# A change to a kernel

A Trainium2 kernel in Tile. Each change is traced through the code before it is run; then its result is given, and at the end why.

## The inputs

From the reference program:

~~~python
D_MODEL = 1024
BATCH = 1
SEQ = 1024
DEPTH = 1
DEC_BATCH = 8
DEC_SEQ = 1
PAST_LEN = 8192
PAGE_SIZE = 128
D_MIX = D_MODEL
GROUP_W = D_MIX // 4
S5_CH = 16
S5_GROUPS = GROUP_W // S5_CH
S5_P = 64
SSD_HEADDIM = 64
SSD_HEADS = GROUP_W // SSD_HEADDIM
SSD_NGROUPS = 2
SSD_N = 64
SSD_CONV = 4
SSD_XBC = GROUP_W + 2 * SSD_NGROUPS * SSD_N
SSD_CHUNK = 64
HG_EXPAND = 64
HG_HEADS = GROUP_W // HG_EXPAND
HG_DV = GROUP_W // HG_HEADS
LB_FLOOR = 1e-30
GLA_HEADS = 4
GLA_DK = GROUP_W // 2 // GLA_HEADS
GLA_DV = GROUP_W // GLA_HEADS
GLA_RANK = 16
GLA_TAU = 16.0
VEC_CHUNK = 32
D_FF = 4 * D_MODEL
EPS = 1e-6
SPLITS = (GROUP_W,
          GROUP_W, SSD_XBC, SSD_HEADS,
          HG_HEADS * HG_EXPAND, HG_HEADS * HG_EXPAND, HG_HEADS * HG_DV, GROUP_W,
          GLA_HEADS * GLA_DK, GLA_HEADS * GLA_DK, GLA_HEADS * GLA_DV, GROUP_W, GLA_RANK)
N_IN = sum(SPLITS)
SPLIT_POINTS = tuple(int(v) for v in np.cumsum(SPLITS)[:-1])
_first_inputs = setup_inputs
~~~

The reference program's inputs, by name, type and shape:

~~~text
x_prompt: float32 [1, 1024, 1024]
x_sample: float32 [8, 1, 1024]
state_s5_re: float32 [1, 8, 16, 64]
state_s5_im: float32 [1, 8, 16, 64]
state_ssd_conv: float32 [1, 8, 3, 512]
state_ssd: float32 [1, 8, 4, 64, 64]
state_hgrn: float32 [1, 8, 4, 64, 64]
state_gla: float32 [1, 8, 4, 32, 64]
norm_mix_g: float32 [1, 1024]
w_in: float32 [1, 1024, 2836]
s5_lam_re: float32 [1, 16, 64]
s5_lam_im: float32 [1, 16, 64]
s5_log_dt: float32 [1, 16]
s5_b_re: float32 [1, 16, 64, 16]
s5_b_im: float32 [1, 16, 64, 16]
s5_c_re: float32 [1, 16, 16, 64]
s5_c_im: float32 [1, 16, 16, 64]
s5_d: float32 [1, 256]
s5_w_glu: float32 [1, 256, 256]
s5_b_glu: float32 [1, 256]
ssd_conv_w: float32 [1, 4, 512]
ssd_conv_b: float32 [1, 512]
ssd_dt_bias: float32 [1, 4]
ssd_a_log: float32 [1, 4]
ssd_d: float32 [1, 4]
ssd_norm_g: float32 [1, 256]
hg_lb_logits: float32 [1, 256]
hg_norm_g: float32 [1, 256]
gla_w_gk2: float32 [1, 16, 128]
gla_b_gk: float32 [1, 128]
gla_norm_g: float32 [1, 64]
w_out: float32 [1, 1024, 1024]
norm_mlp_g: float32 [1, 1024]
w_up: float32 [1, 1024, 4096]
w_down: float32 [1, 4096, 1024]
norm_final_g: float32 [1024]
~~~

## The kernel

This version passes the check below. Parts that the changes do not touch are left out, as marked.

~~~python
import math
from contextlib import ExitStack
import numpy as np
import concourse.bass as bass
import concourse.tile as tile
from concourse import mybir
F32 = mybir.dt.float32
F32R = mybir.dt.float32r
I32 = mybir.dt.int32
AF = mybir.ActivationFunctionType
OP = mybir.AluOpType
T = 1032
TP = 1024
NS = 8
HW = [512, 520]
H0 = [0, 512]
CK = [[(0, 512)], [(0, 260), (260, 520)]]
WM = 520
EPS = 1e-6
MAGIC = 12582912.0
IN_TILES = {
    'u0': 'u', 'u1': 'u',
# ... lines 23 to 27 left out
    'hg0': [(1796, 1924)], 'hg1': [(1924, 2052)],
    'gq0': [(2052, 2180)], 'gk0': [(2180, 2308)],
    'gv0': [(2308, 2436)], 'gv1': [(2436, 2564)],
    'gg0': [(2564, 2692)], 'gg1': [(2692, 2820)],
}
IN_ORDER = ['u0', 'u1', 'hi0', 'hi1', 'hf0', 'hf1', 'hq0', 'hq1', 'gk0', 'gq0', 'gv0', 'gv1',
            'x0', 'x1', 'x2', 'x3', 'hg0', 'hg1', 'gg0', 'gg1', 'z0', 'z1']
S5_PERM = np.arange(256).reshape(8, 2, 16).transpose(1, 2, 0).reshape(256)
def _layout(items):
    d, o = {}, 0
    for n, w in items:
        d[n] = (o, w)
        o += w
    return d, o
PRM, NPRM = _layout([('g1', 8), ('g2', 8), ('gf', 8), ('cw', 16), ('cb', 4), ('dtb', 4), ('alog', 4),
                     ('dsk', 2), ('sng', 2), ('lbl', 2), ('hng', 2), ('bgk', 1), ('gng', 1), ('wgk', 128)])
PS5, NPS5 = _layout([('lre', 8), ('lim', 8), ('ldt', 8), ('bglu', 2), ('Bre', 128), ('Bim', 128), ('Cre', 128),
                     ('Cim', 128), ('sd', 128), ('dsel', 16), ('iota', 128), ('wglu', 512)])
CST, NCST = _layout([('ident', 128), ('tri', 128), ('mneg', 128), ('bo64', 128), ('o256', 128),
                     ('ones', 128), ('id32', 32), ('sel2', 2), ('sel4', 4)])
def host_consts():
    c = np.zeros((128, NCST), np.float32)
    def put(n, v):
        o, w = CST[n]
        c[:, o:o + w] = v
    i = np.arange(128)
    put('ident', np.eye(128))
    put('tri', i[:, None] <= i[None, :])
    put('mneg', np.where(i[:, None] <= i[None, :], 0.0, -1e30))
    put('bo64', (i[:, None] // 64 == i[None, :] // 64) / 64.0)
    put('o256', 1.0 / 256)
    put('ones', 1.0)
    put('id32', i[:, None] % 32 == np.arange(32)[None, :])
    put('sel2', i[:, None] // 64 == np.arange(2)[None, :])
    put('sel4', i[:, None] // 32 == np.arange(4)[None, :])
    m = np.zeros((128, 5, 16), np.int32)
    j = i % 32
    for l in range(5):
        h = 1 << l
        blk = np.arange(16) // h
        m[:, l] = (j[:, None] // (2 * h) == blk[None, :]) & (j[:, None] % (2 * h) < h)
    return c, m.reshape(128, 80)
class Prio:
    def __init__(self, tc, off):
        self.tc, self.off = tc, off
    def __enter__(self):
        self.tc.cur_priority += self.off
    def __exit__(self, *a):
        self.tc.cur_priority -= self.off
MIX_ORDER = (0, 1, 4, 5, 6, 7, 2, 3)
R_PRIO, R_LOAD = -3000000, True
DL_AT = 4
W_BUFS = 3, 4, 4
L_BUFS = 4, 6, 6
W_AT, S_AT, C_AT, P_AT = (0, 1, 7), 2, 7, 7
def width(ap):
    return int(np.prod(ap.shape[1:]))
class Kern:
    def __init__(self, tc, ctx, I, O):
        self.tc, self.nc, self.ctx, self.I, self.O = tc, tc.nc, ctx, I, O
        self.uid = 0
        self.pe = self.lat = self.dlat = 0.0
    def first(self):
        return Prio(self.tc, -1000000)
    def n(self, s):
        self.uid += 1
        return f"{s}_{self.uid}"
    def b(self, shape, name='t'):
        pool, tag, nb = self.here[:3]
        return pool.tile([128] + list(shape), F32, tag='b' + tag, name=self.n(name), bufs=nb)
    def q8(self, shape, name='t'):
        pool, tag = self.here[:2]
        return pool.tile([128] + list(shape), F32, tag='q' + tag, name=self.n(name), bufs=2)
    def sm(self, shape, tag, dt=F32, bufs=1):
        return self.smp.tile([128] + list(shape), dt, tag=tag, name=self.n(tag), bufs=bufs)
    def px(self, name='px'):
        tags = self.here[3]
        tags.append(tags.pop(0))
        return self.ps.tile([128, 512], F32, tag=tags[0], name=self.n(name), bufs=2)
    def pm(self, name='pm'):
        return self.ps.tile([128, 512], F32, tag='pm', name=self.n(name), bufs=4)
    def prm(self, n):
        o, w = PRM[n]
        return self.PR[:, o:o + w]
    def p5(self, n):
        o, w = PS5[n]
        return self.P5[:, o:o + w]
    def cst(self, n):
        o, w = CST[n]
        return self.CS[:, o:o + w]
    def act(self, out, in_, f=AF.Copy, **k):
        self.lat += 250 + width(out) / 1.2
        return self.nc.scalar.activation(out, in_, f, **k)
    def dve(self, out):
        self.lat += 90 + width(out) / 0.96
    def tt(self, out, a, b_, op=OP.mult):
        self.dve(out)
        return self.nc.vector.tensor_tensor(out, a, b_, op)
    def ts(self, out, a, s1, s2=None, op0=OP.mult, op1=None):
        self.dve(out)
        if s2 is None:
            return self.nc.vector.tensor_scalar(out, a, s1, None, op0=op0)
        return self.nc.vector.tensor_scalar(out, a, s1, s2, op0=op0, op1=op1)
    def stt(self, out, a, s, b_, op0, op1):
        self.dve(out)
        return self.nc.vector.scalar_tensor_tensor(out, a, s, b_, op0=op0, op1=op1)
    def cp(self, out, a):
        self.dve(out)
        return self.nc.vector.tensor_copy(out, a)
    def after(self, inst, other):
        self.tc.add_manual_dep(inst.ins, other.ins.name, mybir.DependencyInfo(mybir.DependencyClass.NoSync, mybir.DependencyReason.DATA),
                               reason='order')
    def mm(self, out, l, r, start=True, stop=True, token=None, **k):
        n, m = width(r), width(l)
        if l.dtype == F32R:
            self.pe += n / 2.4
        elif m > 64:
            self.pe += 426 if n < 128 else 1.7 * n
        else:
            self.pe += max(80, 1.05 * n) if m > 32 else max(34, 0.58 * n)
        i = self.nc.tensor.matmul(out, l, r, start=start, stop=stop, **k)
        if token:
            self.tc.stamp_issue_order_token(i.ins, token)
        return i
    def dma(self, out, in_):
        self.dlat = 3200
        return self.nc.sync.dma_start(out, in_)
    def tr(self, out, in_, k=128, base=0):
        self.pe += 109
        o = CST['ident'][0]
        return self.nc.tensor.transpose(out, in_, self.CS[base:base + k, o + base:o + base + k])
    def split(self, hi, lo, x):
        self.act(hi, x)
        self.tt(lo, x, hi.bitcast(F32), OP.subtract)
    def mixed(self, hf, k, x):
        w = HW[hf]
        if 'dbg' in self.O:
            self.dma(self.O['dbg'][k, :, H0[hf]:H0[hf] + w], x[:, :w])
        if self.M[hf] is None:
            self.dma(self.MX[hf][k], x[:, :w])
            self.stored[hf].append(k)
        else:
            self.mix_split(hf, k, x)
    def mix_split(self, hf, k, x):
        M, w = self.M[hf], HW[hf]
        self.split(M[:, k, :w], M[:, 8 + k, :w], x[:, :w])
    def mix_load(self, hf, ks):
        w = HW[hf]
        for k in ks:
            x = self.mp.tile([128, WM], F32, tag='b', name=self.n('mx'), bufs=13)
            self.dma(x[:, :w], self.MX[hf][k])
            self.mix_split(hf, k, x)
    def wprep(self, src, off=-1000000, pool=None, pin=False):
        parts = []
        with Prio(self.tc, off):
            p, nr, nh, nl = (pool,) + L_BUFS if pool else (self.wp,) + W_BUFS
            for c in (slice(0, 512), slice(512, 1024)):
                raw = p.tile([128, 512], F32, tag='raw', name=self.n('raw'), bufs=nr)
                hi = p.tile([128, 512], F32R, tag='hi', name=self.n('hi'), bufs=nh)
                lo = p.tile([128, 512], F32R, tag='lo', name=self.n('lo'), bufs=nl)
                d = self.nc.sync.dma_start(raw, src[:, c])
                if pin:
                    self.tc.keep_in_program_order(d)
                self.split(hi, lo, raw)
                parts.append((hi, lo))
        return lambda k: (t[:, k % 4 * 128:k % 4 * 128 + 128] for t in parts[k // 4])
    def mm3(self, hf, ps, whi, wlo, xhi, xlo, start, stop):
        for a, (w, x) in enumerate(((whi, xhi), (whi, xlo), (wlo, xhi))):
            for p, (c0, c1) in zip(ps, CK[hf]):
                self.mm(p[:, :c1 - c0], w, x[:, c0:c1], start=start and a == 0, stop=stop and a == 2)
    def lnexp(self, inst, name='natural_log_exp_and_others'):
        p = self.nc.scalar.preload_act_table_set(name)
        self.after(p, inst)
        return p
    def rstd(self, out, ssq, newton=True, table=None):
        ln = self.act(out, ssq, AF.Ln, bias=self.epsb)
        if table:
            self.after(ln, table)
        self.act(out, out, AF.Exp, scale=-0.5)
        if newton:
            n = out.shape[-1]
            t = self.sp.tile([128, 512], F32, tag='nw', name=self.n('nw'), bufs=1)[:, :n]
            self.tt(t, out, out)
            self.stt(t, ssq, EPS, t, OP.add, OP.mult)
            self.ts(t, t, -0.5, 1.5, OP.mult, OP.add)
            self.last = self.tt(out, out, t)
    def aexp(self, out, x, w):
        g = lambda i: self.sm([w], f'ae{i}_{w}')
# ... lines 216 to 228 left out
    def drive(self, main, *strands):
        active = [[g, 0.0, None, [], here] for g, here in strands]
        main_ok, main_on, main_here = None, True, (None, None, None, ['px', 'py'])
        while main_on or active:
# ... lines 233 to 235 left out
            if a and (a[1] <= self.pe or not can):
# ... lines 237 to 248 left out
                a[1] = self.pe + self.wait()
                if isinstance(r, list):
                    a[3] = [[g, a[1], None, [], a[4]] for g in r]
                    active += a[3]
# ... lines 253 to 261 left out
    def wait(self):
        return self.lat * 1.5 + self.dlat + 400
    def need(self, hf, *names):
        return lambda: self.done[hf].issuperset(names)
    def setup(self):
        tc, nc, ctx = self.tc, self.nc, self.ctx
        pool = lambda n, **k: ctx.enter_context(tc.tile_pool(name=n, bufs=1, **k))
        self.cpool = pool("cp")
        self.wp = pool("wp")
        self.sp = pool("sp")
        self.hp = pool("hp")
        self.dp = pool("dp", space=bass.MemoryType.DRAM)
        self.ps = pool("ps", space=bass.MemoryType.PSUM)
        self.PR = self.cpool.tile([128, NPRM], F32, name='PR')
        self.CS = self.cpool.tile([128, NCST], F32, name='CS')
        self.MK = self.cpool.tile([128, 80], I32, name='MK')
        with Prio(tc, -4000000):
            nc.sync.dma_start(self.PR, self.I['prm'])
            self.wdl = self.cpool.tile([128, 8, 32], F32, name='wdl')
            nc.sync.dma_start(self.wdl, self.I['w_dl'])
            self.tt(self.wdl, self.wdl, self.prm('g1')[:, :, None].to_broadcast([128, 8, 32]))
        self.epsb = self.cpool.tile([128, 1], F32, name='epsb')
        nc.vector.memset(self.epsb, EPS)
        self.mean = self.cpool.tile([128, 128], F32, name='mean')
        nc.vector.memset(self.mean, 1.0 / 1024)
        self.PJ = [{n: self.dp.tile([64, 1024] if n in ('u0', 'u1') else [128, w], F32, name=f'pj{n}{h}') for n in IN_ORDER}
                   for h, w in enumerate(HW)]
        self.XD = [[self.dp.tile([128, w], F32, name=f'xd{h}{n}') for n in range(8)] for h, w in enumerate(HW)]
        self.MX = [[self.dp.tile([128, w], F32, name=f'mx{h}{n}') for n in range(8)] for h, w in enumerate(HW)]
        self.PJS = [self.dp.tile([128, NS], F32, name=f'pjs{s}') for s in range(2)]
        self.rpool = None
        self.steps = [None, None]
        self.stored, self.pdl, self.DL, self.dld = [[], []], [None, None], [None, None], [None, None]
        self.X, self.M, self.done = [None, None], [None, None], [set(), set()]
    def slab(self, name):
        return self.hp.tile([128, 16, WM], F32R, tag='H', name=self.n(name), bufs=1)
    def right(self, name):
        if self.rpool is not None:
            self.rpool.close()
        self.rpool = ExitStack()
        return self.rpool.enter_context(self.tc.tile_pool(name=name, bufs=1, reuse_waits='tile', side='right'))
    def slab_right(self, name):
        return self.right(name).tile([128, 16, WM], F32R, name=name)
    def rows(self, name):
        return self.hp.tile([128, WM], F32, tag='R', name=self.n(name), bufs=2)
    def load(self, out, in_):
        self.tc.keep_in_program_order(self.nc.sync.dma_start(out, in_))
    def early(self, k):
        if k in W_AT:
            self.W0.append(self.wprep(self.I['w_in'][W_AT.index(k)], 0, pin=True))
        if k == S_AT:
            self.load(self.P5[:, :24], self.I['ps5'][:, :24])
        if k == C_AT:
            self.load(self.CS, self.I['cst'])
        if k == P_AT:
            self.load(self.P5[:, 24:], self.I['ps5'][:, 24:])
            self.load(self.MK, self.I['msk'])
    def prep_x(self, hf):
# ... lines 320 to 322 left out
        for k in range(8):
            if hf:
                x, sq = (self.sp.tile([128, WM], F32, tag='io', name=self.n(n), bufs=4)[:, :w] for n in ('x', 'sq'))
            else:
                x, sq = (self.b([WM], n)[:, :w] for n in ('x', 'sq'))
            self.load(x, self.I['xT'][k, :, H0[hf]:H0[hf] + w])
            if hf == 0:
# ... lines 330 to 332 left out
            with Prio(self.tc, 0 if hf else 500000):
                self.sq_last = self.act(sq, x, AF.Square)
            self.stt(Hs[:, 8 + k, :w], x, g, Hs[:, k, :w].bitcast(F32), OP.mult, OP.subtract)
            if k == 0:
                dl = self.ps.tile([128, 512], F32, tag='py', name=self.n('dl'), bufs=2)
# ... lines 338 to 340 left out
            self.pdl[hf] = dl
            yield sq
    def spill_dl(self, hf, R):
        w, dl = HW[hf], self.smp.tile([128, 136], F32, name=f'dl{hf}')
        for j in range(4):
            r, c1 = slice(32 * j, 32 * j + 32), w if j == 3 else 128 * j + 128
            self.tt(dl[r, :c1 - 128 * j], self.pdl[hf][r, :c1 - 128 * j], R[r, 128 * j:c1])
        nc = self.nc
        self.DL[hf], self.dld[hf] = dl, self.dp.tile([128, 136], F32, name=f'dld{hf}')
        nc.gpsimd.dma_start(self.dld[hf][:, :128], dl[:, :128])
        if hf:
            nc.gpsimd.dma_start(self.dld[hf][96:112, 128:136], dl[96:112, 128:136])
        self.done[hf].add('dl')
    def sum_rows(self, hf, ps, x, start, stop):
        for p, (c0, c1) in zip(ps, CK[hf]):
            self.mm(p[:, :c1 - c0], self.mean, x[:, c0:c1], start, stop)
    def row_factors(self, hf, ps, table=None):
        R = self.rows('R')
        for p, (c0, c1) in zip(ps, CK[hf]):
            self.rstd(R[:, c0:c1], p[:, :c1 - c0], table=table)
        return R
    def square_factors(self, hf, ssq, last):
        table = self.lnexp(last)
        ps = [self.px() for _ in CK[hf]]
        self.sum_rows(hf, ps, ssq, True, True)
        with self.first():
            return self.row_factors(hf, ps, table)
    def product(self, hf, wt, Hs, ks=range(8)):
        ps = [self.pm() for _ in CK[hf]]
        w = HW[hf]
        for i, k in enumerate(ks):
            self.mm3(hf, ps, *wt(i), Hs[:, k, :w], Hs[:, 8 + k, :w], i == 0, i == 7)
            yield
        return [(p[:, :c1 - c0], c0, c1) for p, (c0, c1) in zip(ps, CK[hf])]
    def inproj(self, hf):
        Hs, pend = self.X[hf], []
        ssq = self.sp.tile([128, WM], F32, tag='ssq', name=self.n('ssq'), bufs=1) if hf == 0 else None
        pr = [self.ps.tile([128, 512], F32, tag='py', name='pr', bufs=2)] if hf == 0 else None
        for i, name in enumerate(IN_ORDER):
            if hf == 0 and 4 <= i < 12:
                with self.first():
                    sq = next(self.px1)
                    if i == 4:
                        self.cp(ssq, sq)
                    else:
                        self.tt(ssq, ssq, sq, OP.add)
            if hf == 0 and i == 16:
                ps = [self.pm() for _ in CK[1]]
# ... lines 389 to 394 left out
            if i == 1 and hf == 0:
                with Prio(self.tc, R_PRIO):
                    self.sum_rows(hf, pr, self.sq0, True, True)
                    self.R0 = self.row_factors(hf, pr, self.lnexp(self.sq_last) if R_LOAD else None)
                    self.R0_ins = self.last
                self.done[0].add('R0')
            if i == DL_AT and hf == 0:
                self.spill_dl(0, self.R0)
            pend.append((name, ps))
            if hf or i >= 2:
                for a in pend:
# ... lines 406 to 408 left out
    def spill(self, hf, R, name, ps):
        nc, w = self.nc, HW[hf]
        e = self.sp.tile([128, WM], F32, tag='io', name=self.n('ev'), bufs=4)
        if name in ('u0', 'u1'):
# ... lines 413 to 420 left out
            d = self.PJ[hf][name]
            nc.gpsimd.dma_start(bass.AP(tensor=d.tensor, offset=d.offset, ap=[[128, 128], [16384, 4], [1, 128]]),
                                e[:, :512].rearrange("p (j n) -> p j n", j=4))
            if hf:
                nc.gpsimd.dma_start(self.PJS[int(name[1])], e[:, 512:520])
        else:
            for p, c0, c1 in ps:
                self.tt(e[:, c0:c1], p, R[:, c0:c1])
            if name[:2] in ('hg', 'gg', 'z0', 'z1', 'hq'):
                self.act(e[:, :w], e[:, :w], AF.Silu)
            nc.gpsimd.dma_start(self.PJ[hf][name], e[:, :w])
        self.done[hf].add(name)
    def get(self, hf, name):
        t = self.b([WM], name)
        self.dma(t[:, :HW[hf]], self.PJ[hf][name])
        return t
    def s5_setup(self):
# ... lines 438 to 448 left out
        c1 = 6.28125
# ... lines 450 to 464 left out
        self.L = L = s5.tile([128, 2, 8, 5], F32, name='Lpow')
# ... lines 466 to 501 left out
        def cmul(ore, oim, a_re, a_im, b_re, b_im, t1, t2, neg_im=False):
            self.tt(t1, a_re, b_re)
            self.tt(t2, a_im, b_im)
            self.tt(ore, t1, t2, OP.subtract)
            self.tt(t1, a_re, b_im)
            self.tt(t2, a_im, b_re)
            if neg_im:
                self.stt(oim, t1, -1.0, t2, OP.mult, OP.subtract)
            else:
                self.tt(oim, t1, t2, OP.add)
# ... lines 512 to 515 left out
        W = self.q8([2, 8, 128], 'W')
        self.Q = s5.tile([128, 2, 8, 128], F32, name='Q')
        wr, wi = self.b([8, 4, 16], 'wr'), self.b([8, 4, 16], 'wi')
        for dst, p0, step, br, bi, neg in ((W, 3, -1, bb[:, 0], bb[:, 1], False), (self.Q, 1, 1, v3('Cre'), v3('Cim'), True)):
            nc.gpsimd.memset(dst, 0.0)
            for j in range(4):
                lr = self.L[:, 0, :, p0 + step * j][:, :, None].to_broadcast([128, 8, 16])
# ... lines 523 to 537 left out
        io = P('iota')[:, None, :].to_broadcast([128, 8, 128])
        ar_ = self.q8([2, 8, 128], 'ar')
        a, r = ar_[:, 0], ar_[:, 1]
        bcn = lambda x: x[:, :, None].to_broadcast([128, 8, 128])
# ... lines 542 to 551 left out
        self.sn, self.cs = s5.tile([128, 8, 128], F32, name='sn'), s5.tile([128, 8, 128], F32, name='cs')
        self.act(self.sn, a, AF.Sin, scale=2 * math.pi)
        self.act(r, a, AF.Sin, scale=math.pi)
        self.act(r, r, AF.Square)
        self.ts(self.cs, r, -2.0, 1.0, OP.mult, OP.add)
        a4 = g('v')
        self.m4 = s5.tile([128, 8], F32, name='m4')
        self.ts(a4, ar, 4.0)
        self.aexp(self.m4, a4, w)
        self.G = s5.tile([128, 2, 8, 128], F32, name='G')
# ... lines 562 to 578 left out
        Kd = self.dp.tile([2, 16, 8, 7, 16], F32, name='Kd')
        z = self.sm([2, 48], 's5z')
        nc.vector.memset(z, 0.0)
        self.nc.gpsimd.dma_start(bass.AP(tensor=Kd.tensor, offset=Kd.offset, ap=[[224, 128], [112, 2], [1, 48]]), z)
        for s in range(2):
            for j in range(4):
                r = slice(64 * s + 16 * j, 64 * s + 16 * j + 16)
                self.nc.gpsimd.dma_start(bass.AP(tensor=Kd.tensor, offset=Kd.offset + s * 14336 + (6 - j) * 16,
                                 ap=[[896, 16], [112, 8], [1, 16]]), kt[r])
        self.TT = s5.tile([128, 8, 128], F32, name='TT')
        nc.gpsimd.memset(self.TT, 0.0)
        for s in range(2):
            for j in range(4):
                r = slice(64 * s + 16 * j, 64 * s + 16 * j + 16)
                self.nc.gpsimd.dma_start(self.TT[r, :, 64 * s:64 * s + 64],
                         bass.AP(tensor=Kd.tensor, offset=Kd.offset + s * 14336 + (3 - j) * 16,
                                 ap=[[896, 16], [112, 8], [1, 64]]))
        self.hc = s5.tile([128, 2, 8], F32, name='hc')
        self.hl = s5.tile([128, 2, 8], F32, name='hl')
        nc.vector.memset(self.hl, 0.0)
        nc.vector.memset(self.hc, 0.0)
    def s5(self, hf):
        nc = self.nc
        ns = 8 * hf
        N = 128 + ns
        yd = self.dp.tile([128, 8, N], F32, name=f'yd{hf}')
        yield self.need(hf, 'u0', 'u1')
        U = self.q8([8, 128 + 2 * ns], 'U')
        if hf:
            nc.gpsimd.memset(U[:, :, 0:8], 0.0)
            nc.gpsimd.memset(U[:, :, 136:144], 0.0)
        for s in range(2):
            self.dma(U[64 * s:64 * s + 64, :, ns:ns + 128], self.PJ[hf][f'u{s}'].rearrange("p (g n) -> p g n", g=8))
# ... lines 612 to 618 left out
        Y = self.q8([8, N], 'Y')
        for q in range(2):
# ... lines 621 to 625 left out
            for g0 in (0, 2):
                pr, pi = self.px(), self.px()
                for k in range(2):
                    for ri, p in enumerate((pr, pi)):
                        self.mm(p[:, k * N:k * N + N], self.G[:, ri, 4 * q + g0 + k], u[:, g0 + k, ns:ns + N])
                vr, vi = (p[:, :2 * N].rearrange("p (g n) -> p g n", g=2) for p in (pr, pi))
# ... lines 632 to 708 left out
        for s in range(2):
# ... lines 710 to 715 left out
            self.act(z[:, :w], z[:, :w], AF.Gelu_apprx_tanh)
            zt.append(z)
        self.lat += 3500
        yield
# ... lines 720 to 733 left out
    def vtok(self, v):
        V = self.b([4, 128], 'V')
        p = self.px()
        for c in range(4):
            self.tr(p[:, c * 128:(c + 1) * 128], v[:, c * 128:(c + 1) * 128])
        self.act(V, p.rearrange("p (a b) -> p a b", a=4))
        return V
    def srows(self, vs):
        p = self.px()
        for i in range(2):
            self.tr(p[:8, i * 128:(i + 1) * 128], vs[i][:, 512:520])
        s = self.sm([256], 'srow')
        self.act(s[:8], p[:8, :256])
        return s
    def head_rows(self, out, rows):
        self.dma(bass.AP(tensor=out.tensor, offset=out.offset, ap=[[64, 8], [512, 4], [1, 64]]),
                 rows[:8].rearrange("p (h v) -> p h v", v=64))
    def gated(self, hf, nm, q, k, f, vn, Tp, H, sel, state, o_state, p_state, mixi, gn, gates):
        nc = self.nc
        KD = 128 // H
        w = HW[hf]
        vs = [self.get(hf, n) for n in vn]
        S = self.smp.tile([128, Tp, 5, 64], F32, tag=nm + 'S', name=self.n('S'))
# ... lines 757 to 761 left out
        Q = self.q8([Tp, H, 512], 'Q')
        nc.gpsimd.memset(Q, 0.0)
        yield
        V = [self.vtok(v) for v in vs]
        if hf:
            sv = self.dp.tile([4, 512], F32, name=nm + 'sv')
            self.head_rows(sv, self.srows(vs))
        pr = []
        for t in range(Tp):
            for s in range(H):
                r = slice(s * KD, s * KD + KD)
                self.tt(Q[r, t, s], q[t][r, :512], f[t][r, :512])
            pr.append(self.b([512], 'prod'))
            self.tt(pr[t], q[t][:, :512], k[t][:, :512])
        yield
# ... lines 777 to 782 left out
        D = self.b([16, 32], 'D')
        self.tt(D, self.cst('id32')[:, None, :].to_broadcast([128, 16, 32]), dg[:, :16, None].to_broadcast([128, 16, 32]))
        P = self.q8([16, 128], 'P')
        nc.gpsimd.memset(P, 0.0)
        F = [None] * Tp
        yield [self.levels(t, Tp, H, KD, Q, k[t], f[t], D, P, F) for t in range(Tp)]
# ... lines 789 to 792 left out
        for t in range(Tp):
            Kt.append(self.vtok(k[t]))
        yield
        kv = self.px('kv')
# ... lines 797 to 811 left out
        o = [self.b([WM], 'o') for _ in range(2)]
        for ot in range(2):
            po, tk = self.px('po'), self.n('bank')
            for c in range(4):
                first = not hf and c == 0
                for ph in range(1 if first else 2):
                    for s2 in range(2):
                        h = ot * 2 + s2
                        t, s = divmod(h, H)
                        out = po[64 * s2:64 * s2 + 64, c * 128:(c + 1) * 128]
                        if ph == 0:
                            self.mm(out, V[ot][:, c, s2 * 64:s2 * 64 + 64], P[:, (t * 4 + c) * H + s], True, first, tk)
                        else:
                            self.mm(out, S[:, t, c], Q[:, t, s, c * 128:(c + 1) * 128], False, True, tk)
            self.act(o[ot][:, :512], po)
        if hf:
            po = self.px('pos')
            sts, qbs = [], []
            for t in range(Tp):
# ... lines 831 to 835 left out
                qb = self.smp.tile([128, H, 8], F32, tag=nm + 'qb', name=self.n('qb'), bufs=Tp)
                nc.vector.memset(qb, 0.0)
                bc = lambda x: x[t][:, 512:520, None].to_broadcast([128, 8, 64])
                self.tt(st, st, bc(f))
                self.tt(vb, vb, bc(k))
                self.tt(st, st, vb, OP.add)
                self.dma(o_state[:, t], st)
                for s in range(H):
                    r = slice(s * KD, s * KD + KD)
                    self.cp(qb[r, s], q[t][r, 512:520])
                sts.append(st)
                qbs.append(qb)
            yield
            for t in range(Tp):
                out = po[64 * t:64 * t + 64, :8 * H].rearrange("p (s b) -> p s b", b=8)
                for b_ in range(8):
                    self.mm(out[:, :, b_], sts[t][:, b_], qbs[t][:, :, b_])
                for s in range(H):
                    h = t * H + s
                    self.act(o[h // 2][64 * (h % 2):64 * (h % 2) + 64, 512:520], po[64 * t:64 * t + 64, s * 8:s * 8 + 8])
        sq, rs = (self.q8([2, WM], n) for n in ('osq', 'ors'))
        for ot in range(2):
            last = self.act(sq[:, ot, :w], o[ot][:, :w], AF.Square)
        table = self.lnexp(last, 'natural_log')
        yield self.need(hf, *gates)
        for ot in range(2):
            for c0, c1 in CK[hf]:
                p = self.px()
                self.mm(p[:, :c1 - c0], self.cst('bo64'), sq[:, ot, c0:c1])
                self.after(self.act(rs[:, ot, c0:c1], p[:, :c1 - c0], AF.Ln, bias=self.epsb), table)
        self.act(rs[:, :, :w], rs[:, :, :w], AF.Exp, scale=-0.5)
        for ot in range(2):
            gt = self.get(hf, gates[ot])
            self.stt(gt[:, :w], o[ot][:, :w], gn[ot], gt[:, :w], OP.mult, OP.mult)
            self.tt(gt[:, :w], gt[:, :w], rs[:, ot, :w])
            self.mixed(hf, mixi + ot, gt)
    def levels(self, t, Tp, H, KD, Q, kt, ft, D, P, F):
        nc = self.nc
        K, Ff = kt[:, :512], ft[:, :512]
        Hc = 4 * H
        at = slice(t * Hc, (t + 1) * Hc)
        for l in range(7):
            m = 1 << l
            if l < 5:
                lv = self.px('lv')
                for c in range(4):
                    for b_ in range(4):
# ... lines 883 to 885 left out
                msk = self.MK[:, l * 16:(l + 1) * 16]
                nb = 16 // m
                ov = D[:, at].rearrange("p a (n w) -> p a n w", w=2 * m)[:, :, :, m:]
                mv = msk.rearrange("p (n w) -> p n w", w=m)[:, None].to_broadcast([128, Hc, nb, m])
                dv = lv[:, :Hc * 16].rearrange("p (a n w) -> p a n w", a=Hc, w=m)
                self.dve(dv)
# ... lines 892 to 914 left out
            nf = self.smp.tile([128, n2], F32, tag=f'F{l}', name=self.n('F'), bufs=2)
# ... lines 916 to 930 left out
    def hgrn_setup(self):
        lb, t = self.sm([2], 'lb'), self.sm([2], 'lbt')
        lg = self.prm('lbl')
        self.tt(t, lg, lg, OP.subtract)
        self.act(t, t, AF.Exp)
        self.nc.vector.reciprocal(lb, t)
        self.tt(t, t, lb)
        self.tt(lb, t, t, OP.subtract)
        self.lbf, self.ol = self.sm([2], 'lbf'), self.sm([2], 'lbo')
        self.ts(self.lbf, lb, 1e-30, None, OP.max)
        self.ts(self.ol, lb, -1.0, 1.0, OP.mult, OP.add)
    def hgrn(self, hf):
# ... lines 943 to 945 left out
        for i in range(2):
# ... lines 947 to 951 left out
            self.ts(sn[:, :w], sn[:, :w], self.ol[:, i:i + 1])
            f.append(sp)
            k.append(sn)
        q = [self.get(hf, f'hq{i}') for i in range(2)]
        yield from self.gated(hf, 'hg', q, k, f, ['hi0', 'hi1'], 2, 2, self.cst('sel2'), self.I['st_hg'], self.O['s_hg'], self.O['p_hg'],
                   4, [self.prm('hng')[:, i:i + 1] for i in range(2)], ['hg0', 'hg1'])
    def gla(self, hf):
# ... lines 959 to 967 left out
        for c0, c1 in CK[hf]:
            p = self.px()
            self.mm(p[:, :c1 - c0], self.prm('wgk')[:16], dl[:16, c0:c1])
            last = self.act(t1[:, c0:c1], p[:, :c1 - c0], AF.Abs, bias=bg)
            self.ts(al[:, c0:c1], p[:, :c1 - c0], bg, 0.0, OP.add, OP.min)
        self.after(self.act(t1[:, :w], t1[:, :w], AF.Exp, scale=-1.0), self.lnexp(last))
        self.act(t1[:, :w], t1[:, :w], AF.Ln, bias=1.0)
        self.tt(al[:, :w], al[:, :w], t1[:, :w], OP.subtract)
# ... lines 976 to 978 left out
        k = self.get(hf, 'gk0')
        yield from self.gated(hf, 'gl', [q], [k], [al], ['gv0', 'gv1'], 1, 4, self.cst('sel4'), self.I['st_gl'], self.O['s_gl'],
                   self.O['p_gl'], 6, [self.prm('gng')] * 2, ['gg0', 'gg1'])
    def ssd_setup(self):
        self.halo = self.smp.tile([128, 4, 3], F32, tag='halo', name='halo')
        self.nc.vector.memset(self.halo, 0.0)
        self.da = self.smp.tile([128, 4], F32, tag='da', name='da')
        self.aexp(self.da, self.prm('alog'), 4)
    def ssd_steps(self, hf):
# ... lines 988 to 992 left out
        W = 20
        g = lambda n: self.sm([W], 'dt' + n)
        x = g('x')
        nc.vector.memset(x, 0.0)
# ... lines 997 to 1020 left out
        p = self.px()
        self.mm(p[:, 0:16], self.cst('tri'), la[:, :16])
        self.mm(p[:, 64:80], self.cst('ones'), la[:, :16])
        cum, tot, wt = g('c'), g('o'), g('w')
        self.cp(cum[:, :16], p[:, 0:16])
# ... lines 1026 to 1030 left out
        for g_ in range(2):
# ... lines 1032 to 1038 left out
        cd = self.dp.tile([16, 128], F32, name=f'cd{hf}')
# ... lines 1040 to 1042 left out
    def ssd(self, hf):
# ... lines 1044 to 1052 left out
        xb = [self.b([3 + WM], 'xb') for _ in range(4)]
        for i, x in enumerate(xb):
            self.cp(x[:, 0:3], self.halo[:, i])
            self.dma(x[:, 3:3 + w], self.PJ[hf][f'x{i}'])
        for i, x in enumerate(xb):
            self.cp(self.halo[:, i], x[:, 512:515])
            a = self.b([WM], 'xa')
# ... lines 1060 to 1069 left out
            self.act(a[:, :w], a[:, :w], AF.Silu)
            xa.append(a)
        if hf:
            self.dma(self.O['p_cv'], self.halo)
            self.dma(self.O['s_cv'], xn)
        X, B, C = xa[:2], xa[2], xa[3]
        dt_, la, cum, wt, dec, cd = self.steps[hf]
        E = self.q8([16, 128], 'E')
        self.dma(E, bass.AP(tensor=cd.tensor, offset=cd.offset, ap=[[0, 128], [1, 2048]]))
        V, Vw = self.q8([2, 4, 256], 'V'), None
        V, Vw = V[:, 0], V[:, 1]
        for c0 in (0, 2):
# ... lines 1082 to 1090 left out
        S = self.smp.tile([128, 5, 2, 64], F32, tag='ssS', name=self.n('S'))
# ... lines 1092 to 1112 left out
        for g_ in range(2):
# ... lines 1114 to 1116 left out
        for j in range(16):
            self.stt(E[:, j], E[:, j], cum[:, j:j + 1], self.cst('mneg'), OP.subtract, OP.min)
        self.act(E, E, AF.Exp)
        yield
        Eg = E.rearrange("p (c g s) i -> p c g s i", g=2, s=2)
        for g_ in range(2):
# ... lines 1123 to 1132 left out
        for g_ in range(2):
# ... lines 1134 to 1144 left out
        if hf:
# ... lines 1146 to 1150 left out
            sd = self.dp.tile([4, 512], F32, name='ssdv')
            dd = self.dp.tile([2, 16], F32, name='ssdd')
# ... lines 1153 to 1169 left out
                                                               ap=[[0, 64], [1, 512]]))
                self.tt(st, st, db[:, :, s_:s_ + 1].to_broadcast([128, 8, 64]))
                self.tt(vb, vb, B[:, 512:520, None].to_broadcast([128, 8, 64]))
                self.tt(st, st, vb, OP.add)
                self.dma(self.O['s_ssd'][:, s_], st)
                yield
                out = pos[64 * s_:64 * s_ + 64, :16].rearrange("p (g b) -> p g b", b=8)
                for b_ in range(8):
                    self.mm(out[:, :, b_], st[:, b_], cb[:, :, b_])
            for g_ in range(2):
                self.act(y[g_][:, 512:520], pos[:, g_ * 8:g_ * 8 + 8])
        sq = []
        for g_ in range(2):
            z = self.get(hf, f'z{g_}') if hf else zs[g_]
            self.stt(y[g_][:, :w], X[g_][:, :w], self.prm('dsk')[:, g_:g_ + 1], y[g_][:, :w], OP.mult, OP.add)
            self.tt(y[g_][:, :w], y[g_][:, :w], z[:, :w])
            q = self.b([WM], 'ysq')
            last = self.act(q[:, :w], y[g_][:, :w], AF.Square)
            sq.append(q)
        table = self.lnexp(last, 'natural_log')
        yield
        rs = self.b([WM], 'yrs')
        for c0, c1 in CK[hf]:
            p = self.px()
            for g_ in range(2):
                self.mm(p[:, :c1 - c0], self.cst('o256'), sq[g_][:, c0:c1], g_ == 0, g_ == 1)
            self.rstd(rs[:, c0:c1], p[:, :c1 - c0], newton=False, table=table)
        for g_ in range(2):
            self.stt(y[g_][:, :w], y[g_][:, :w], self.prm('sng')[:, g_:g_ + 1], rs[:, :w], OP.mult, OP.mult)
            self.mixed(hf, 2 + g_, y[g_])
    def sumsq(self, hf, x, n, ssq, sq=None):
        w = HW[hf]
        if n == 0:
            last = self.act(ssq[:, :w], x, AF.Square)
        else:
            if sq is None:
                sq = self.sp.tile([128, WM], F32, tag='io', name=self.n('sq'), bufs=4)
            last = self.act(sq[:, :w], x, AF.Square)
            self.tt(ssq[:, :w], ssq[:, :w], sq[:, :w], OP.add)
        return last
    def outproj(self, hf):
        nc, w = self.nc, HW[hf]
        H2 = self.slab('h2')
        ssq = self.sp.tile([128, WM], F32, tag='ssq', name=self.n('ssq'), bufs=1)
        for n in range(8):
            wt = self.wprep(self.I['w_out'][n])
            x = self.sp.tile([128, WM], F32, tag='io', name=self.n('x2'), bufs=4)[:, :w]
            nc.sync.dma_start(x, self.I['xT'][n, :, H0[hf]:H0[hf] + w])
            ps = yield from self.product(hf, wt, self.M[hf], MIX_ORDER)
            with self.first():
# ... lines 1220 to 1224 left out
                self.sumsq(hf, x, n, ssq)
                nc.gpsimd.dma_start(self.XD[hf][n], x)
            if hf:
                self.finish(n)
        return H2, ssq
    def inverse_squares(self, hf, ssq):
        R = self.rows('R')
        ps = [self.px() for _ in CK[hf]]
        self.sum_rows(hf, ps, ssq, True, True)
        for p, (c0, c1) in zip(ps, CK[hf]):
            self.ts(R[:, c0:c1], p[:, :c1 - c0], EPS, None, OP.add)
            self.nc.vector.reciprocal(R[:, c0:c1], R[:, c0:c1])
        return R
    def residual(self, hf, Y, n, R):
        w = HW[hf]
        x = self.sp.tile([128, WM], F32, tag='io', name=self.n('xr'), bufs=4) if hf else \
            self.mp.tile([128, WM], F32, tag='b', name=self.n('xr'), bufs=13)
        self.nc.sync.dma_start(x[:, :w], self.XD[hf][n])
        y = Y[:, n, :w]
        self.tt(y, y, R[:, :w])
        self.tt(y, y, x[:, :w], OP.add)
    def squares(self, a, c0, c1, r):
        self.act(r, r, AF.Square)
        self.split(a[:, 0, c0:c1], a[:, 1, c0:c1], r)
    def up(self, a, ps, hf, R=None):
        for p, c0, c1 in ps:
            r = self.sp.tile([128, WM], F32, tag='io', name=self.n('r'), bufs=4)[:, :c1 - c0]
# ... lines 1252 to 1257 left out
            else:
                self.act(a[:, 0, c0:c1], r, AF.Square)
                self.tt(r, r, r)
                self.tt(a[:, 1, c0:c1], r, a[:, 0, c0:c1].bitcast(F32), OP.subtract)
    def collect(self, Y, n, ps, first):
        for p, c0, c1 in ps:
            if first:
                self.act(Y[:, n, c0:c1], p)
            else:
                self.tt(Y[:, n, c0:c1], p, Y[:, n, c0:c1], OP.add)
    def hidden(self):
        return self.fp.tile([128, 2, WM], F32R, tag='a', name=self.n('a'), bufs=4)
    def down(self, hf, wt, A, pp, n2, fs):
        for f in fs:
            self.mm3(hf, pp[n2], *wt(n2 * 4 + f), A[f][:, 0], A[f][:, 1], f == 0, f == 3)
            yield
    def pieces(self, hf, ps):
        return [(p[:, :c1 - c0], c0, c1) for p, (c0, c1) in zip(ps, CK[hf])]
    def pp(self, hf):
        return [[self.pm() if n2 == 0 or not hf else self.px() for _ in CK[hf]] for n2 in range(2)]
    def mlp(self, hf, H2, ssq):
        for fb in range(8):
            if hf and fb:
                A, first = yield from self.fast_up(fb, H2, R1 if fb == 7 else None)
            else:
                A, first = [], None
                for f in range(4):
                    wt = self.wprep(self.I['w_up'][fb * 4 + f])
                    A.append(self.hidden())
                    ps = yield from self.product(hf, wt, H2)
                    if not hf and fb == f == 1:
                        R = self.inverse_squares(hf, ssq)
# ... lines 1290 to 1300 left out
            if fb == 0:
                Y = self.fp.tile([128, 8, WM], F32, tag='Y', name=self.n('Y'), bufs=1)
# ... lines 1303 to 1317 left out
        if hf:
            yield from self.close(A, Y, self.sp.tile([128, WM], F32, tag='ssq', name=self.n('ssq'), bufs=1), first)
        else:
            self.final = Y, R, self.sp.tile([128, 512], F32, tag='nw', name=self.n('fsq'), bufs=1)
    def differences(self, H2):
        h = 260
        self.TS = TS = self.late.tile([128, 4, 4, 2, h], F32R, name='TS')
        io = lambda n: self.sp.tile([128, WM], F32, tag='io', name=self.n(n), bufs=4)
        for k in range(4):
# ... lines 1327 to 1334 left out
            self.stt(t4, t2, -1.0, b2[:, :h], OP.mult, OP.subtract)
            for i, t in enumerate((t12, t34)):
                v = TS[:, k, 2 * i:2 * i + 2]
                t = t.rearrange("p (i c) -> p i c", i=2)
                self.act(v[:, :, 0], t)
                self.tt(v[:, :, 1], t, v[:, :, 0].bitcast(F32), OP.subtract)
    def right_block(self, H2, i, k):
        h = 260
        if i[0] == 'B':
            k, c = k + 4 * (i[1] == '2'), slice(0, h) if i[2] == '1' else slice(h, 2 * h)
            return H2[:, k, c], H2[:, 8 + k, c]
        return (self.TS[:, k, int(i[1]) - 1, j] for j in range(2))
    def pair_weights(self, fb, pr):
        t = lambda tag, nb, dt=F32: self.late.tile([128, 512], dt, tag=tag, name=self.n(tag), bufs=nb)
        out = {}
        def put(n, x):
            hi, lo = t('hi', L_BUFS[1], F32R), t('lo', L_BUFS[2], F32R)
            self.split(hi, lo, x)
            out[n] = hi, lo
        with Prio(self.tc, -1000000):
            raw = []
            for f in range(2):
                for c in range(2):
                    x = t('raw', L_BUFS[0])
                    self.nc.gpsimd.dma_start(x, self.I['w_up'][fb * 4 + 2 * pr + f][:, 512 * c:512 * c + 512])
                    raw.append(x)
            a11, a12, a21, a22 = raw
            s = lambda a, b: (lambda o: (self.tt(o, a, b, OP.add), o)[1])(t('s', 3))
# ... lines 1363 to 1372 left out
    def seventh(self, W, H2, bank, a, b, start):
        hi, lo = W[a]
        for k in range(4):
            c = slice(128 * k, 128 * k + 128)
            xh, xl = self.right_block(H2, b, k)
            for i, (w, x) in enumerate(((hi, xh), (hi, xl), (lo, xh))):
                self.mm(bank, w[:, c], x, start and k == i == 0, k == 3 and i == 2, skip_group_check=True)
        yield
    def fast_up(self, fb, H2, R):
        h, A = 260, [self.hidden() for _ in range(4)]
        U = {}
        def step(pr, i):
# ... lines 1385 to 1391 left out
            u = lambda n: self.late.tile([128, h], F32, tag=n, name=self.n(n), bufs=2)
            def out(f, c, x, bk, sign):
                r = self.sp.tile([128, WM], F32, tag='io', name=self.n('r'), bufs=4)[:, :h]
                c0, c1 = c * h, c * h + h
                self.tt(r, bk, x, OP.add)
                if R:
                    self.stt(r, r, 0.0, R[:, c0:c1], OP.max if sign > 0 else OP.min, OP.mult)
                else:
                    self.act(r, r, AF.Relu, scale=float(sign))
                self.squares(A[f], c0, c1, r)
# ... lines 1402 to 1421 left out
        if fb == 7:
            W = [self.wprep(self.I['w_dn'][7, q], pool=self.late if q > 1 else None, pin=True) for q in range(4)]
# ... lines 1424 to 1435 left out
    def last_down(self, W, A, p, n, fs, c):
        c0, c1 = CK[1][c]
        for f in fs:
            hi, lo = W[n // 2](n % 2 * 4 + f)
            for a, (wt, i) in enumerate(((hi, 0), (hi, 1), (lo, 0))):
                self.mm(p, wt, A[f][:, i, c0:c1], f == 0 and a == 0, f == 3 and a == 2)
            yield
    def finish(self, i):
        Y, R, ssq = self.final
        w = HW[0]
        if i < 8:
            self.residual(0, Y, i, R)
            self.last = self.sumsq(0, Y[:, i, :w], i, ssq, self.mp.tile([128, WM], F32, tag='b', name=self.n('sq'), bufs=13))
        elif i == 8:
            self.final = Y, self.square_factors(0, ssq, self.last), ssq
        elif i > 8:
            for n in range(4 * (i - 9), 4 * (i - 8)):
# ... lines 1453 to 1455 left out
    def close(self, A, X2, ssq, first):
        nc = self.nc
        W, pp = first
        for c in (1, 0):
            c0, c1 = CK[1][c]
            for n in range(8):
# ... lines 1462 to 1467 left out
                sq = ssq[:, c0:c1] if n == 0 else self.sp.tile([128, WM], F32, tag='io', name=self.n('sq'), bufs=4)[:, c0:c1]
                with self.first():
                    last = self.tt(x, p, x, OP.add)
                    self.act(sq, x, AF.Square)
                    if 0 < n < 7:
                        self.tt(ssq[:, c0:c1], ssq[:, c0:c1], sq, OP.add)
                    self.act(x, x, AF.Copy, scale=self.prm('gf')[:, n:n + 1])
            p = self.px()[:, :c1 - c0]
            self.mm(p, self.mean, ssq[:, c0:c1], True, False)
            self.mm(p, self.mean, sq, False, True)
            with self.first():
                R = self.rows('R')[:, c0:c1]
                self.rstd(R, p)
            if c:
                R1, c2 = R, c1 - c0
                continue
            for c0, c1, R, wait in ((c2, c2 + c2, R1, last), (0, c2, R, None)):
                for n in range(0, 8, 2):
                    x = X2[:, n:n + 2, c0:c1]
# ... lines 1487 to 1491 left out
    def main(self):
# ... lines 1493 to 1503 left out
        self.late = self.ctx.enter_context(self.tc.tile_pool(name="late", bufs=1, reuse_waits='tile'))
        yield from self.mlp(1, *a)
    def side(self):
# ... lines 1507 to 1515 left out
        mb = self.mid.enter_context(self.tc.tile_pool(name="mb", bufs=1, reuse_waits='tile'))
        self.M[1] = mb.tile([128, 16, WM], F32R, name='mixB')
# ... lines 1518 to 1523 left out
    def side2(self):
        yield self.need(0, 'yp')
        self.here[0] = self.yp
        yield from self.ssd_steps(0)
        yield from self.gla(0)
        self.M[0] = self.slab_right('mixA')
        self.mix_load(0, self.stored[0])
        yield self.need(0, 'ssd')
        self.done[0].add('mix')
    def run(self):
        tc = self.tc
        self.setup()
        es = self.ctx
        self.smp = es.enter_context(tc.tile_pool(name="smp", bufs=1))
        self.carry = {n: self.smp.tile([128, t, 64], F32, tag='ca' + n, name='ca' + n) for n, t in (('hg', 2), ('gl', 1), ('ss', 2))}
        self.mid = mid = ExitStack()
        self.mp = mid.enter_context(tc.tile_pool(name="mp", bufs=1))
        e5 = ExitStack()
        self.s5p = e5.enter_context(tc.tile_pool(name="s5p", bufs=1))
        self.s5p_close = e5.close
        here = [self.mp, '', 13, ['px']]
        self.here, self.W0 = here, []
        self.P5 = self.s5p.tile([128, NPS5], F32, name='P5')
        with Prio(self.tc, -2000000):
            for k, sq in enumerate(self.prep_x(0)):
                if k == 0:
                    self.sq0 = sq
                else:
                    with Prio(self.tc, 500000):
                        self.tt(self.sq0, self.sq0, sq, OP.add)
        self.px1 = self.prep_x(1)
        self.drive(self.main(), (self.side(), here), (self.side2(), [None, 'y', 7, ['py']]))
        self.rpool.close()
OUTS = {
# ... lines 1558 to 1561 left out
def lay_in(d):
    f = np.float32
    A = lambda n: np.asarray(d[n])
# ... lines 1565 to 1570 left out
    for n in IN_ORDER:
        rs = IN_TILES[n]
        if rs == 'u':
            i = int(n[1])
            t = w[:, S5_PERM[i * 128:(i + 1) * 128]]
        else:
            t = np.concatenate([w[:, r[0]:r[1]] if isinstance(r, tuple) else np.zeros((1024, r), f) for r in rs], 1)
        tiles.append(t.reshape(8, 128, 128).transpose(1, 0, 2).reshape(128, 1024))
    out['w_in'] = c(np.stack(tiles))
# ... lines 1580 to 1589 left out
    def put(n, v):
        o, wd = PRM[n]
        pr[:, o:o + wd] = v
# ... lines 1593 to 1604 left out
    put('gng', np.tile(A('gla_norm_g')[0], 2)[:, None])
# ... lines 1606 to 1608 left out
    def put5(n, v):
        o, wd = PS5[n]
        p5[:, o:o + wd] = v
# ... lines 1612 to 1654 left out
def build(tc, I, O):
    with ExitStack() as ctx:
        Kern(tc, ctx, I, O).run()
def kernel(**inputs):
    import concourse.bacc as _bacc
    from concourse.bass_utils import run_bass_kernel_spmd as _run
    nc = _bacc.Bacc("TRN2", target_bir_lowering=False, num_devices=1)
    arrays = {f"in_{k}_dram": v for k, v in lay_in(inputs).items()}
    I = {k[3:-5]: nc.dram_tensor(k, v.shape, mybir.dt.from_np(v.dtype), kind="ExternalInput").ap() for k, v in arrays.items()}
    O = {k: nc.dram_tensor(f"out_{k}_dram", s, F32, kind="ExternalOutput").ap() for k, s in OUTS.items()}
    with tile.TileContext(nc, schedule_with_timeline_sim=True) as tc:
        build(tc, I, O)
    r = _run(nc, [arrays], core_ids=[0])
    return lay_out({k: r.results[0][f"out_{k}_dram"] for k in OUTS})
~~~

## The check

Each version is built for the chip and then run in the instruction-level simulator with its race detector on. The run must end, and the outputs must be finite and agree with the reference within bounds. A version can fail by a data race, a semaphore race, a deadlock, NaN or inf, wrong values, a read of memory that it has not written, or a refusal by the build. The simulator fills memory that was never written with NaN and refuses most reads of bytes that still belong to an earlier tile. Tile gives a tile its slot at its first write; tiles of one tag take their slots in the order in which the code first writes them, while other ready work may be reordered; a deadlock over slots is found when the kernel is built. The race detector takes semaphore waits and drains, with what follows from them, as order. Queue order serves between TensorE's matmuls and transposes, except in the row-tile case below; on another engine it does not order a compute instruction's write after an earlier compute instruction's read, whatever the distance. It also counts as data races, when nothing orders them, two engines on one PSUM bank and 32-partition quadrant, reads included; two matmuls from different row tiles of one tiling mode into one bank and quadrant; and two Pool instructions in which different Q7 cores both read or both write the same 16 partitions, the cores being counted from each operand's start partition. A wait on an engine's compute instruction covers its earlier compute instructions. Most reads of SBUF or PSUM bytes last written under another tensor's name are refused, padding included.

## Change 1, to the kernel above

~~~diff
--- before.py
+++ after.py
@@ -43,8 +43,7 @@
                      ('dsk', 2), ('sng', 2), ('lbl', 2), ('hng', 2), ('bgk', 1), ('gng', 1), ('wgk', 128)])
 PS5, NPS5 = _layout([('lre', 8), ('lim', 8), ('ldt', 8), ('bglu', 2), ('Bre', 128), ('Bim', 128), ('Cre', 128),
                      ('Cim', 128), ('sd', 128), ('dsel', 16), ('iota', 128), ('wglu', 512)])
-CST, NCST = _layout([('ident', 128), ('tri', 128), ('mneg', 128), ('bo64', 128), ('o256', 128),
-                     ('ones', 128), ('id32', 32), ('sel2', 2), ('sel4', 4)])
+CST, NCST = _layout([('ident', 128), ('tri', 128), ('mneg', 128), ('ones', 128), ('id32', 32), ('sel2', 2), ('sel4', 4)])
 def host_consts():
     c = np.zeros((128, NCST), np.float32)
     def put(n, v):
@@ -54,8 +53,6 @@
     put('ident', np.eye(128))
     put('tri', i[:, None] <= i[None, :])
     put('mneg', np.where(i[:, None] <= i[None, :], 0.0, -1e30))
-    put('bo64', (i[:, None] // 64 == i[None, :] // 64) / 64.0)
-    put('o256', 1.0 / 256)
     put('ones', 1.0)
     put('id32', i[:, None] % 32 == np.arange(32)[None, :])
     put('sel2', i[:, None] // 64 == np.arange(2)[None, :])
@@ -92,12 +89,12 @@
     def n(self, s):
         self.uid += 1
         return f"{s}_{self.uid}"
-    def b(self, shape, name='t'):
+    def b(self, shape, name='t', dt=F32):
         pool, tag, nb = self.here[:3]
-        return pool.tile([128] + list(shape), F32, tag='b' + tag, name=self.n(name), bufs=nb)
-    def q8(self, shape, name='t'):
+        return pool.tile([128] + list(shape), dt, tag='b' + tag, name=self.n(name), bufs=nb)
+    def q8(self, shape, name='t', dt=F32):
         pool, tag = self.here[:2]
-        return pool.tile([128] + list(shape), F32, tag='q' + tag, name=self.n(name), bufs=2)
+        return pool.tile([128] + list(shape), dt, tag='q' + tag, name=self.n(name), bufs=2)
     def sm(self, shape, tag, dt=F32, bufs=1):
         return self.smp.tile([128] + list(shape), dt, tag=tag, name=self.n(tag), bufs=bufs)
     def px(self, name='px'):
@@ -284,6 +281,11 @@
         nc.vector.memset(self.epsb, EPS)
         self.mean = self.cpool.tile([128, 128], F32, name='mean')
         nc.vector.memset(self.mean, 1.0 / 1024)
+        self.bo64, self.o256 = (self.cpool.tile([128, 128], F32R, name=n) for n in ('bo64', 'o256'))
+        nc.gpsimd.memset(self.o256.bitcast(F32), 1.0 / 256)
+        nc.gpsimd.memset(self.bo64.bitcast(F32), 0.0)
+        for i in (0, 64):
+            nc.gpsimd.memset(self.bo64[i:i + 64, i:i + 64].bitcast(F32), 1.0 / 64)
         self.PJ = [{n: self.dp.tile([64, 1024] if n in ('u0', 'u1') else [128, w], F32, name=f'pj{n}{h}') for n in IN_ORDER}
                    for h, w in enumerate(HW)]
         self.XD = [[self.dp.tile([128, w], F32, name=f'xd{h}{n}') for n in range(8)] for h, w in enumerate(HW)]
@@ -853,15 +855,17 @@
                 for s in range(H):
                     h = t * H + s
                     self.act(o[h // 2][64 * (h % 2):64 * (h % 2) + 64, 512:520], po[64 * t:64 * t + 64, s * 8:s * 8 + 8])
-        sq, rs = (self.q8([2, WM], n) for n in ('osq', 'ors'))
+        sq, rs = self.q8([4, WM], 'osq', F32R), self.q8([2, WM], 'ors')
         for ot in range(2):
-            last = self.act(sq[:, ot, :w], o[ot][:, :w], AF.Square)
+            last = self.act(rs[:, ot, :w], o[ot][:, :w], AF.Square)
+            self.split(sq[:, ot, :w], sq[:, 2 + ot, :w], rs[:, ot, :w])
         table = self.lnexp(last, 'natural_log')
         yield self.need(hf, *gates)
         for ot in range(2):
             for c0, c1 in CK[hf]:
                 p = self.px()
-                self.mm(p[:, :c1 - c0], self.cst('bo64'), sq[:, ot, c0:c1])
+                for i in range(2):
+                    self.mm(p[:, :c1 - c0], self.bo64, sq[:, 2 * i + ot, c0:c1], i == 0, i == 1)
                 self.after(self.act(rs[:, ot, c0:c1], p[:, :c1 - c0], AF.Ln, bias=self.epsb), table)
         self.act(rs[:, :, :w], rs[:, :, :w], AF.Exp, scale=-0.5)
         for ot in range(2):
@@ -1185,14 +1189,16 @@
             self.tt(y[g_][:, :w], y[g_][:, :w], z[:, :w])
             q = self.b([WM], 'ysq')
             last = self.act(q[:, :w], y[g_][:, :w], AF.Square)
-            sq.append(q)
+            r = [self.b([WM], 'ysr', F32R)[:, :w] for _ in range(2)]
+            self.split(*r, q[:, :w])
+            sq += r
         table = self.lnexp(last, 'natural_log')
         yield
         rs = self.b([WM], 'yrs')
         for c0, c1 in CK[hf]:
             p = self.px()
-            for g_ in range(2):
-                self.mm(p[:, :c1 - c0], self.cst('o256'), sq[g_][:, c0:c1], g_ == 0, g_ == 1)
+            for i, q in enumerate(sq):
+                self.mm(p[:, :c1 - c0], self.o256, q[:, c0:c1], i == 0, i == 3)
             self.rstd(rs[:, c0:c1], p[:, :c1 - c0], newton=False, table=table)
         for g_ in range(2):
             self.stt(y[g_][:, :w], y[g_][:, :w], self.prm('sng')[:, g_:g_ + 1], rs[:, :w], OP.mult, OP.mult)
~~~

### Trace

1. The hunks, in order.
 - `CST` drops `bo64` and `o256`. It goes from 6·128+32+2+4 = 806 columns to 550.
 - `host_consts` drops the two matching `put` calls.
 - `b` and `q8` take a `dt`, default `F32`. Tags and buffer counts stay.
 - `setup` adds two `[128,128]` F32R tiles in `cpool` and four Pool memsets through an F32 view.
 - `gated` makes `sq` a `[4, WM]` F32R tile. `rs` takes the squares first, and `split` fills the halves. Each chunk of one PSUM tile gets two matmuls instead of one.
 - `ssd` adds two F32R tiles of tag `b` per group. Each chunk gets four matmuls, with flags at `i == 0` and `i == 3`.

2. Do the removed constants leave a stale index? `cst(n)` looks up the offset by name, and `ident` stays at 0, which `tr` uses. `CS` is `[128, NCST]` and is loaded whole by `self.load(self.CS, self.I['cst'])`, from an array that `host_consts` also sizes by `NCST`. The printed uses of the old names are exactly the two that the diff replaces. `lay_in` is partly left out, and no printed line there builds `cst` another way.

3. Who writes the new constants? `o256` is filled whole with 1/256. `bo64` is zeroed whole, then `[0:64, 0:64]` and `[64:128, 64:128]` get 1/64. That equals the old matrix, ones where i//64 == j//64, divided by 64. Both values are powers of two, so a reduced mantissa keeps them exact. The view is made by `.bitcast(F32)` of the same tile, so the bytes are written under their own tensor.

4. Do the `bo64` memsets race on Pool? The zeroing starts at partition 0, so partitions 64–79 belong to core 4. The last memset starts at partition 64; counted from the operand's start, core 0 writes partitions 64–79. Columns 64–127 of those partitions are written by both, and by different cores. The Trainium skill's GPSIMD page says that consecutive Pool instructions are no barrier between cores and asks for a wait on the producer's semaphore. Queue order alone would therefore be a race.
 Tile records write-after-write through its access history on each tile, and emits a wait where the required tick is ahead of the engine's observed tick. The two writes overlap in bytes of one tile, so a recorded edge exists. Nothing printed puts them in a critical section or drops the edge to NoSync. The edge closes this only if Tile emits a wait on Pool's own tick. The printed kernel relies on same-engine ordering of that sort on VectorE, for instance `self.tt(t1, a_re, b_re)` and later `self.tt(t1, a_re, b_im)`, but cores do not differ there. This remains the sharpest new access, with Tile's edge as its order.
 The memset of `[0:64, 0:64]` starts at 0, so core k matches core k of the zeroing.

5. Are the memsets legal? They write SBUF from Pool as 4-byte F32, starting at partitions 0 and 64. Is the matmul legal? Both operands are F32R: `self.bo64` with `sq[:, 2 * i + ot, c0:c1]`, and `self.o256` with `q[:, c0:c1]`. The passing `mm3` already uses F32R on both sides, with widths 512 and 260. Outputs are F32 in one bank, at most 512 columns.
 One difference stands: every printed earlier F32R operand was produced by an instruction with F32R output, and these constants are produced through an F32 view. The Trainium skill does not say that the producer must round, so a refusal cannot be derived. It is kept as residual risk.

6. The `gated` data, for hf=1, w=520. At ot=0, `rs[:,0]` = square, `sq[:,0]` = hi and `sq[:,2]` = lo. At ot=1, `sq[:,1]` and `sq[:,3]` are filled. The matmuls for ot=0 read index 0 (i=0, start) and index 2 (i=1, stop). For ot=1 they read 1 and 3. The sum hi+lo restores the square almost to fp32. With hf=0, w=512 and one chunk, no unwritten column is read.
 The `Ln` writes `rs[:, ot, c0:c1]` over the square, which `split` has read on ScalarE and VectorE. These are recorded accesses of the same tile, and the write also depends on PSUM, whose matmuls need both halves. The WAR is therefore ordered even through data.

7. Does the activation table suffer? `last` is the Square, and `lnexp(last, 'natural_log')` places the preload after it, while the Copy in `split` of ot=1 is issued later than `last`. It may run after the preload. Copy is filler present in every set by the skill's ScalarE page, so either placement computes the same. In `ssd`, the same holds for the Copy after the `ysq` Square.

8. Slots of tag `q`, two buffers. `rs` is now first written before `sq`, although `tile()` is called the other way round. Slots go at first write: `rs` takes one and `sq` the other. `Q` and `P` were last read by the `po` matmuls, already issued, and neither waits for `rs` or `sq`. There is no yield between the two first writes. No cycle arises.

9. Slots of tag `b` in `ssd`. `side2` waits on `need(0, 'ssd')`, so `ssd` belongs to the strand whose `here` holds 13; `side` is partly left out. At g_=0 the live tiles are X0, X1, y0, y1, two z tiles, `ysq` and two `ysr`: 9, or 11 if B and C are counted. At g_=1 X0 and z0 are done, so it is X1, y0, y1, z1, the new `ysq` and four `ysr`: 9. For `yrs`: y0, y1, four `ysr` and itself, 7. None exceeds 13.
 Could `mix_load` hold the rest? Each of its tiles frees after its own split into the slab, which depends on no `ysr`.

10. The `ssd` sum: `sq` = [hi0, lo0, hi1, lo1], four matmuls, start at 0 and stop at 3, into one `px` bank. `*r` are views `[:, :w]`, so `c1` of 512 or 520 stays inside. The reused names `r`, `q` and `i` are not read afterwards in the printed tail.

11. Space. `cpool` loses 1024 bytes from `CS` and gains 2·512, net zero. Tag `q` had 8192 as its largest ([16,128], [2,8,128]) and now holds 4·520·4 = 8320, plus 128 per slot, 256 per pool, and at most 512 where both pools are open. Tag `b` is unchanged at 13 slots. The full total cannot be formed, since pool openings in `main` are left out.

12. Weighing. Values, flags, slots and table use close. What remains is the pair of Pool memsets at different start partitions, a possible refusal of constants written through an F32 view, and 256–512 bytes of space. None is certain. The riskiest access is `self.bo64[i:i + 64, i:i + 64]` at i=64 over the zeroing, closed by Tile's write-after-write edge on that tile. The forecast is a pass, with moderate confidence.

Verdict before the run: it passes the check (chance of passing: 60 in 100).

### Result

The version passed the check.

## Why change 1 passed

A near version was refused by the build:

~~~text
AssertionError: memset: ap has dtype dt.float32r, which MEMSET cannot write (the compiler back end fails NEFF generation with NCC_IXCG864, an ISA check); memset a float32 bitcast of the access pattern instead, ap.bitcast(dt.float32), which fills it with the constant's float32 bits (a float32r matmul truncates the low 12 mantissa bits of whatever the tile holds)
  line 1672, in kernel: build(tc, I, O)
  line 1663, in build: Kern(tc, ctx, I, O).run()
  line 1541, in run: self.setup()
  line 285, in setup: nc.gpsimd.memset(self.o256, 1.0 / 256)
~~~

From that version to this one:

~~~diff
--- before.py
+++ after.py
@@ -283,8 +283,8 @@
         nc.vector.memset(self.mean, 1.0 / 1024)
         self.bo64, self.o256 = (self.cpool.tile([128, 128], F32R, name=n) for n in ('bo64', 'o256'))
-        nc.gpsimd.memset(self.o256, 1.0 / 256)
-        nc.gpsimd.memset(self.bo64, 0.0)
+        nc.gpsimd.memset(self.o256.bitcast(F32), 1.0 / 256)
+        nc.gpsimd.memset(self.bo64.bitcast(F32), 0.0)
         for i in (0, 64):
-            nc.gpsimd.memset(self.bo64[i:i + 64, i:i + 64], 1.0 / 64)
+            nc.gpsimd.memset(self.bo64[i:i + 64, i:i + 64].bitcast(F32), 1.0 / 64)
         self.PJ = [{n: self.dp.tile([64, 1024] if n in ('u0', 'u1') else [128, w], F32, name=f'pj{n}{h}') for n in IN_ORDER}
                    for h, w in enumerate(HW)]
~~~

The change could most easily have broken where the two new F32R constants are filled. `bo64` and `o256` are declared F32R because `split` yields F32R halves for the matmuls, yet MEMSET cannot write that dtype. The near version passed `self.o256` straight to `nc.gpsimd.memset`, and the build refused it at that line: "memset: ap has dtype dt.float32r, which MEMSET cannot write". This version writes through `.bitcast(F32)` in all three memset lines, which the message itself names as the accepted form. That rule comes from the message.

The message adds that a float32r matmul truncates the low 12 mantissa bits. 1/256, 1/64 and 0 have empty mantissas, so nothing is lost. The squares keep their accuracy through hi and lo, each multiplied by the constant: `i == 0, i == 1` in `gated`, `i == 0, i == 3` in `ssd`.

A second risk is the memset of `self.bo64[i:i + 64, i:i + 64]` at i=64 over the zeroing. Counted from the operand's start, cores 0–3 rewrite partitions 64–127, which cores 4–7 zeroed. The GPSIMD page asks for a semaphore wait where a Pool instruction reads what a different core wrote; the check counts two such writes as a race too. Tile records the overlapping writes; that it emitted the wait is likely, as the race detector stayed silent.

On a chip. No chip run of this version is shown, and a pass in the simulator leaves that open.

The trace in hindsight. The forecast was right. Step 5 decided it: it saw that the constants are "produced through an F32 view", but left this as "residual risk"; the near version's message settles it, since the F32 bitcast is the required form. Step 4 named the cross-core pair and rested on a guess that Tile emits a wait on Pool's own tick; the clean race check supports that for the simulator only.

Step 9 guessed which strand runs `ssd` from the partly left-out `side`, and its live counts rest on left-out lines of `ssd`. Step 11 could not form the space total; the build accepted it. Its 1024 bytes recount correctly: 806 − 550 = 256 columns.

To carry over. When a constant operand becomes float32r, check that its memset goes through a float32 bitcast and that the value survives losing 12 mantissa bits; when Pool memsets of one tile start at different partitions, so that different Q7 cores write the same 16 partitions, check that a wait or an explicit drain orders them.
